# A change to a kernel

A Trainium2 kernel in raw Bass. Each change is traced through the code before it is run; then its result is given, and at the end why.

## The inputs

From the reference program:

~~~python
D_MODEL = 1024
BATCH = 1
SEQ = 1024
DEPTH = 1
D_MIX = 2 * D_MODEL
SSD_INNER = D_MIX // 2
SSD_HEAD_DIM = 64
SSD_HEADS = SSD_INNER // SSD_HEAD_DIM
SSD_GROUPS = 2
SSD_HEADS_PER_GROUP = SSD_HEADS // SSD_GROUPS
SSD_STATE = 128
CONV_WIDTH = 4
CONV_DIM = SSD_INNER + 2 * SSD_GROUPS * SSD_STATE
CHUNK = 128
POOL_WINDOWS = (2, 4, 8, 16)
POOL_WIDTH = D_MIX - SSD_INNER
POOL_GROUP_DIM = POOL_WIDTH // len(POOL_WINDOWS)
IN_PROJ_DIM = SSD_INNER + CONV_DIM + SSD_HEADS + POOL_WIDTH
MEM_LEN = 256
XATTN_HEADS = 4
XATTN_HEAD_DIM = D_MODEL // XATTN_HEADS
D_FF = int(math.ceil((8 * D_MODEL / 3) / 256) * 256)
EPS = 1e-6
DEPTH_2 = 2
GRID_W = 64
Q_BLOCK = 128
HEAD_DIM = 64
ROPE_THETA = 10000.0
A_HEADS = 8
A_KV_HEADS = 2
A_GROUPS = A_HEADS // A_KV_HEADS
A_Q = A_HEADS * HEAD_DIM
A_KV = A_KV_HEADS * HEAD_DIM
A_OUT = A_Q
B_HEADS = 8
B_NOPE = 64
B_ROPE = 32
B_V = 64
B_Q_LORA = 256
B_KV_LORA = 128
B_OUT = B_HEADS * B_V
C_HEADS = 16
C_KV_HEADS = 4
WINDOW = 128
def setup_inputs(seed=0):
    out = dict(first_inputs(seed))
    for name, value in second_inputs(seed + 1).items():
        if name != "x":
            out[name + "_2"] = value
    return out
def setup_inputs(seed=0):
    import zlib
    import numpy as np
    out = dict(_drawn_inputs(seed))
    spreads = {}
    factors = {'mix_norm': 2.966,
     'conv_b': 3.408,
     'd_skip': 8.0,
     'ssd_norm': 5.334,
     'pool_scale': 5.722,
     'xattn_norm': 8.0,
     'mem_norm': 8.0,
     'ffn_norm': 5.015,
     'final_norm': 2.715,
     'norm_w_2': 8.0,
     'ada_b_2': 4.521,
     'a_q_norm_2': 8.0,
     'a_k_norm_2': 8.0,
     'b_q_lora_norm_2': 8.0,
     'b_kv_lora_norm_2': 8.0,
     'b_w_uq_2': 3.525,
     'b_w_uk_2': 3.68,
     'c_sink_2': 8.0,
     'final_norm_2': 2.834}
    for name, (base, spread) in spreads.items():
        noise = np.random.default_rng([zlib.crc32(name.encode()), seed]).standard_normal(out[name].shape)
        drawn = base * np.exp(spread * noise) if base else spread * noise
        out[name] = __import__('jax').numpy.asarray(drawn.astype(out[name].dtype))
    for name, factor in factors.items():
        out[name] = (out[name] * factor).astype(out[name].dtype)
    return out
~~~

## The kernel

This version passes the check below. Parts that the changes do not touch are left out, as marked.

~~~python
import numpy as np
import concourse.bass as bass
from concourse import mybir
from concourse.alu_op_type import AluOpType as ALU
ACT = mybir.ActivationFunctionType
F32 = mybir.dt.float32
F32R = mybir.dt.float32r
AX = mybir.AxisListType.X
S = 1024
D = 1024
EPS = 1e-6
FF = 2816
# ... lines 13 to 20 left out
    def up(self, key=None):
        self.n += self.by
        if key is not None:
            assert self.table.get(key, self.n) == self.n, key
            self.table[key] = self.n
        return self.sem, self.by
    def to(self, key):
        return self.sem, self.table.get(key, 1) if self.sem is None else self.table[key]
# ... lines 29 to 31 left out
    def wait_ge(self, sem, value):
        return self
    def then_inc(self, sem, by):
        return self
# ... lines 36 to 82 left out
class Kernel:
    def __init__(self, dr, sb, ps):
        self.dr, self.sb, self.P, self.T = dr, sb, ps, sb["T"]
        self.H, self.XH, self.XL = sb["H"], sb["XH"], sb["XL"]
        self.AH, self.AL = sb["AH"], sb["AL"]
        self.order, self.no, self.end, self.count, self.tiles, self.ring = [], {}, {}, {}, {}, 0
# ... lines 89 to 91 left out
    def vec(self, name, i=0, rows=slice(0, 128)):
        a = VECS[name][0]
        return self.sb["vecs"][rows, a + i:a + i + 1]
    def con(self, name, rows=slice(0, 128)):
        a, z = CONSTS[name]
        return self.sb["consts"][rows, a:z]
# ... lines 98 to 100 left out
    def slabs(self, stage, aps, width=128, pairs=(0, 1, 2), whole=False):
        j = 0
        for n, ap in enumerate(aps):
            i = self.no[stage, n] = len(self.order)
# ... lines 105 to 113 left out
    def slab(self, name, ap, end):
        self.no[name] = len(self.order)
        self.end[len(self.order)] = end
        self.order.append(ap)
    def declare(self):
        dr = self.dr
        def cols(w, c0, c1, rows=None):
            v = w if rows is None else w[rows[0] * 128:rows[1] * 128, :]
            return v[:, c0:c1].rearrange("(k p) n -> p k n", p=128)
        def run(w, c0, n, rows=None):
            return [cols(w, c0 + 128 * j, c0 + 128 * j + 128, rows) for j in range(n)]
# ... lines 125 to 137 left out
        self.slabs("z2", run(w_in, 768, 2))
        self.slabs("so", run(w_out, 0, 8, (0, 8)))
# ... lines 140 to 177 left out
    def sp_weights(self, e, upto):
        for i in range(self.loaded, min(upto, len(self.order))):
            ap = self.order[i]
            kb, n = ap.shape[1], ap.shape[2]
            if i > 1:
                e.wait_ge(*self.s.w_lo.to(i - 2))
            dst = self.sb["wf"][i % 2][:, 0:kb * n].rearrange("p (k n) -> p k n", k=kb)
            e.dma_start(dst, ap).then_inc(*self.s.w[i % 2].up(i))
            self.loaded = i + 1
    def act_weights(self, e, i):
        if i < len(self.order):
            m = self.order[i].shape[1] * self.order[i].shape[2]
            e.wait_ge(*self.s.w[i % 2].to(i))
            if i > 1:
                e.wait_ge(*self.s.mm.to(self.end[i - 2]))
            e.activation(self.sb["wh"][i % 2][:, 0:m], self.sb["wf"][i % 2][:, 0:m],
                         ACT.Copy).then_inc(*self.s.w_hi.up(i))
# ... lines 195 to 212 left out
    def tile(self, stage, j, tokens=S):
        slot, m = self.tiles[stage, j]
        return self.P[slot][0:m, 0:tokens]
    def pe_linear(self, e, stage, xh, xl, ready, emptied, tokens=S, width=128, between=None):
        j = 0
        for n in range(self.count[stage][0]):
            i = self.no[stage, n]
# ... lines 220 to 241 left out
    def pe_linear_t(self, e, stage, xh, xl, blocks, emptied):
        for j in range(self.count[stage][0]):
            i = self.no[stage, j]
# ... lines 245 to 257 left out
    def act_tiles(self, e, stage, empty, between=None):
        for j in range(self.count[stage][1]):
            if (stage, j) in self.last_of:
                self.act_weights(e, self.last_of[stage, j] + 2)
            if between and j in between:
                between[j](e)
            empty(e, j)
# ... lines 265 to 334 left out
    def sp_start(self, e):
        e.dma_start(self.sb["vecs"][:, :], self.dr["vecs"]).then_inc(*self.s.vecs.up("in"))
        e.dma_start(self.sb["consts"][:, :], self.dr["consts"]).then_inc(*self.s.consts.up("in"))
        self.sp_weights(e, 2)
        for j in range(8):
            e.dma_start(self.H[:, j, :], self.dr["xT"][:, j, :]).then_inc(*self.s.h[j].up("x"))
    def act_start(self, e):
# ... lines 342 to 344 left out
        self.act_weights(e, 0)
        self.act_weights(e, 1)
# ... lines 347 to 372 left out
    def act_z0(self, e):
        def empty(e, j):
            for i in {0: (), 1: (0, 1)}.get(j, (j,)):
                e.wait_ge(*self.s.dve.to(("z", i)))
                q = self.T[i % 3]
                e.activation(q, q, ACT.Silu).then_inc(*self.s.act.up(("z", i)))
                e.wait_ge(*self.s.act.here())
                e.dma_start(self.dr["gT"][:, i, :], q).then_inc(*self.s.g[i].up("out"))
# ... lines 381 to 385 left out
        self.act_tiles(e, "z0", empty, between)
    def dve_z0(self, e):
        def gate(e, i):
            e.wait_ge(*self.s.mm.to(("z0", i)))
            e.wait_ge(*self.s.act.to(("n0", "r")))
            if i > 1:
                e.wait_ge(*self.s.lo.to(("x1", 3 if i == 2 else 7)))
            e.tensor_tensor(self.T[i % 3], self.tile("z0", i), self.T[3], ALU.mult).then_inc(*self.s.dve.up(("z", i)))
# ... lines 394 to 397 left out
        def empty(e, j):
            for i in {0: (), 1: (0, 1)}.get(j, (j,)):
                gate(e, i)
# ... lines 401 to 418 left out
        sb = self.sb
# ... lines 420 to 437 left out
    def act_pool(self, e):
        sb = self.sb
        e.wait_ge(*self.s.dve.to("pool"))
        def v(g):
# ... lines 442 to 452 left out
            self.act_tiles(e, ("v", g), empty)
        def mix(g):
# ... lines 455 to 464 left out
            self.act_tiles(e, ("mix", g), empty)
        v(0)
        for g in range(4):
# ... lines 468 to 470 left out
            if g:
                self.act_tiles(e, ("po", g - 1), lambda e, t: None)
    def dve_pool(self, e):
        sb = self.sb
# ... lines 475 to 533 left out
    def act_z1(self, e):
        e.wait_ge(*self.s.lo.to(("y", 3, 1)))
        def empty(e, j):
            e.wait_ge(*self.s.mm.to(("z1", j)))
            e.activation(self.T[0], self.tile("z1", j), ACT.Silu).then_inc(*self.s.act.up(("z", 5)))
            e.wait_ge(*self.s.act.here())
            e.dma_start(self.dr["gT"][:, 5, :], self.T[0]).then_inc(*self.s.g[5].up("out"))
        self.act_tiles(e, "z1", empty)
        self.act_tiles(e, ("po", 3), lambda e, t: None)
# ... lines 543 to 551 left out
        for j in range(8):
            e.dma_start(self.H[:, j, :], self.dr["hT"][:, j, :]).then_inc(*self.s.h[j].up(name))
    def pe_conv(self, e):
        self.pe_linear(e, "dt", self.XH, self.XL, self.x1_ready, lambda j: [(self.s.act, "dt")])
        between = {3: self.pe_mem_norm, 10: self.pe_dt_tokens}
        self.pe_linear(e, "conv", self.XH, self.XL, self.x1_ready, lambda n: [(self.s.act, ("ct", n))], between=between)
        self.pe_linear(e, "z2", self.XH, self.XL, self.x1_ready, lambda j: [(self.s.act, ("z", 6 + j))])
    def act_conv(self, e):
        sb = self.sb
        e.wait_ge(*self.s.dve.to("conv"))
        def dt(e, j):
            e.wait_ge(*self.s.mm.to(("dt", 0)))
            e.activation(sb["DT"][:, :], self.tile("dt", 0), ACT.Identity,
                         bias=self.vec("dt_bias", rows=slice(0, 16))).then_inc(*self.s.act.up("dt"))
        def end(e, n):
            j = 8 + n if n < 4 else n - 4
            e.wait_ge(*self.s.dve.to(("ca", n)))
            if j < 8:
                e.activation(sb["XS"][:, j, :], sb["conv_a"][:, :], ACT.Silu,
                             bias=self.vec("conv_b", j)).then_inc(*self.s.act.up(("xs", j)))
            else:
                e.activation(sb["BC"][:, j - 8, :], sb["conv_a"][:, :], ACT.Silu,
                             bias=self.vec("conv_b", j)).then_inc(*self.s.act.up(("bc", j - 8)))
        def empty(e, n):
            e.wait_ge(*self.s.mm.to(("conv", n)))
            if n > 1:
                e.wait_ge(*self.s.dve.to(("ca", n - 2)))
            e.activation(sb["conv_t"][n % 2][:, 3:1027], self.tile("conv", n),
                         ACT.Copy).then_inc(*self.s.act.up(("ct", n)))
            if n:
                end(e, n - 1)
        between = {2: self.act_mem_squares, 3: self.act_mem_norm, 4: self.act_softplus, 6: self.act_dt_end,
                   8: self.act_dt_sums, 10: self.act_dt_tokens}
        self.act_tiles(e, "dt", dt)
        self.act_tiles(e, "conv", empty, between)
        self.act_decay(e, 0)
# ... lines 588 to 601 stand in the diff
        e.wait_ge(*self.s.dve.here())
        e.memset(sb["conv_t"][0][:, 0:3], 0.0).then_inc(*self.s.dve.up())
        e.memset(sb["conv_t"][1][:, 0:3], 0.0).then_inc(*self.s.dve.up("conv"))
        def empty(e, n):
            j, c, CA = (8 + n if n < 4 else n - 4), sb["conv_t"][n % 2], sb["conv_a"][:, :]
            if n:
                e.wait_ge(*self.s.act.to(("bc", n - 1) if n < 5 else ("xs", n - 5)))
            e.wait_ge(*self.s.act.to(("ct", n)))
            e.tensor_scalar(CA, c[:, 0:1024], self.vec("conv_w", 4 * j), None, ALU.mult).then_inc(*self.s.dve.up())
            for i in range(1, 4):
                e.wait_ge(*self.s.dve.here())
                e.scalar_tensor_tensor(out=CA, in0=c[:, i:1024 + i], scalar=self.vec("conv_w", 4 * j + i), in1=CA,
                                       op0=ALU.mult,
                                       op1=ALU.add).then_inc(*self.s.dve.up(("ca", n) if i == 3 else None))
        between = {3: self.dve_mem_norm, 4: self.dve_softplus, 5: self.dve_dt_log, 6: self.dve_dt_end,
                   7: self.dve_dt_sums, 9: self.dve_dt_diagonals}
        self.dve_tiles(e, "dt", lambda e, j: None)
        self.dve_tiles(e, "conv", empty, between)
        self.dve_tiles(e, "z2", lambda e, j: None)
    def sp_conv(self, e):
        self.sp_weights(e, self.no["conv", 4])
        self.sp_spill(e, "spill1", lambda j: [(self.s.dve, ("po", 3, j))])
        for j in range(8):
            e.wait_ge(*self.s.h[j].to("spill1"))
        e.dma_start(self.sb["ME0"][:, :, :], self.dr["memT"]).then_inc(*self.s.me.up("in"))
# ... lines 627 to 635 stand in the diff
        self.sp_rows(e, 3)
        self.sp_weights(e, self.no["so", 2])
    def act_mem_squares(self, e):
        for j in range(8):
            e.wait_ge(*self.s.h[j].to("spill1"))
        e.wait_ge(*self.s.me.to("in"))
        e.activation(self.sb["MQ"][:, :, :], self.sb["ME0"][:, :, :], ACT.Square).then_inc(*self.s.act.up("msq"))
    def mq(self):
        return self.sb["MQ"][:, :, :].rearrange("p k t -> p (k t)")
    def pe_mem_norm(self, e):
        self.pe_rstd(e, "nm", self.mq(), self.s.act.to("msq"), m=2, kb=8)
    def act_mem_norm(self, e):
        self.act_rstd(e, "nm", self.sb["MR"][:, :], m=2)
        e.wait_ge(*self.s.dve.to("mem"))
        for k in range(8):
            x = self.sb["ME0"][:, k, :]
            e.activation(x, x, ACT.Copy, scale=self.vec("mem_norm", k)).then_inc(*self.s.act.up("mem" if k == 7 else None))
    def dve_mem_norm(self, e):
        self.dve_rstd(e, "nm", self.mq(), m=2)
        ME = self.sb["ME0"][:, :, :]
        e.wait_ge(*self.s.act.to(("nm", "r")))
        e.tensor_tensor(ME, ME, self.sb["MR"][:, :].unsqueeze(1).to_broadcast([128, 8, 256]),
                        ALU.mult).then_inc(*self.s.dve.up("mem"))
    def act_softplus(self, e):
        q1, q2, q3, _ = self.sb["dtq"]
        e.wait_ge(*self.s.me.to("out"))
        e.activation(self.sb["DTX"][:, :], self.sb["DT"][:, :], ACT.Copy).then_inc(*self.s.act.up("dtx"))
        e.wait_ge(*self.s.dve.to("abs"))
        e.activation(q1, q1, ACT.Exp, scale=-1.0).then_inc(*self.s.act.up("exp"))
        e.wait_ge(*self.s.dve.to("one+"))
        e.activation(q3, q2, ACT.Ln).then_inc(*self.s.act.up("ln"))
    def dve_softplus(self, e):
        q1, q2, _, _ = self.sb["dtq"]
        DX = self.sb["DTX"][:, :]
        e.wait_ge(*self.s.act.to("dtx"))
        e.scalar_tensor_tensor(out=q1, in0=DX, scalar=-1.0, in1=DX, op0=ALU.mult,
# ... lines 672 to 674 left out
    def dve_dt_log(self, e):
        _, q2, _, q4 = self.sb["dtq"]
        e.wait_ge(*self.s.act.to("ln"))
        e.tensor_scalar(q2, q2, -1.0, None, ALU.add).then_inc(*self.s.dve.up())
        e.wait_ge(*self.s.dve.here())
        e.tensor_scalar(q4, q2, 0.0, None, ALU.is_equal).then_inc(*self.s.dve.up())
        e.wait_ge(*self.s.dve.here())
        e.tensor_tensor(q2, q2, q4, ALU.add).then_inc(*self.s.dve.up())
        e.wait_ge(*self.s.dve.here())
        e.reciprocal(q2, q2).then_inc(*self.s.dve.up())
    def dve_dt_end(self, e):
        q1, q2, q3, q4 = self.sb["dtq"]
        DX = self.sb["DTX"][:, :]
        for out, a, b, op in ((q3, q3, q1, ALU.mult), (q3, q3, q2, ALU.mult), (q4, q4, q1, ALU.mult),
                              (q3, q3, q4, ALU.add)):
            e.wait_ge(*self.s.dve.here())
            e.tensor_tensor(out, a, b, op).then_inc(*self.s.dve.up())
        e.wait_ge(*self.s.dve.here())
        e.scalar_tensor_tensor(out=DX, in0=DX, scalar=0.0, in1=q3, op0=ALU.max,
                               op1=ALU.add).then_inc(*self.s.dve.up("dt"))
    def act_dt_end(self, e):
        e.activation(self.sb["A1"][:, :], self.vec("a_log", rows=slice(0, 16)), ACT.Exp).then_inc(*self.s.act.up("a"))
    def dve_dt_sums(self, e):
        q1 = self.sb["dtq"][0]
        e.wait_ge(*self.s.act.to("a"))
        e.wait_ge(*self.s.dve.to("dt"))
        e.tensor_scalar(q1, self.sb["DTX"][:, :], self.sb["A1"][:, 0:1], -1.0, ALU.mult,
                        ALU.mult).then_inc(*self.s.dve.up())
        e.wait_ge(*self.s.dve.here())
        for c in range(8):
            cs = slice(128 * c, 128 * c + 128)
            e.tensor_tensor_scan(self.sb["ACS"][:, cs], self.con("ones", slice(0, 16)), q1[:, cs], 0.0, ALU.mult,
                                 ALU.add).then_inc(*self.s.dve.up("acs" if c == 7 else None))
    def act_dt_sums(self, e):
        ACS, DEC = self.sb["ACS"], self.sb["DEC"]
        rows, ea = self.sb["dtw"]
# ... lines 711 to 717 stand in the diff
                         scale=-1.0).then_inc(*self.s.act.up())
        e.activation(self.sb["CD"][:, :], ACS[:, 127:1024:128], ACT.Exp).then_inc(*self.s.act.up("dec"))
# ... lines 720 to 726 stand in the diff
        e.tensor_tensor(dd, self.sb["CD"][:, :].unsqueeze(2).to_broadcast([16, 8, 16]),
                        self.sb["consts"][0:16, 0:16].unsqueeze(1).to_broadcast([16, 8, 16]),
                        ALU.mult).then_inc(*self.s.dve.up("dd"))
    def pe_dt_tokens(self, e):
        p3 = self.P[3]
        self.pe_place(e, 3)
        e.wait_ge(*self.s.dve.to("dd"))
        e.wait_ge(*self.s.act.to("ea"))
        for i, src in enumerate((self.sb["DTX"], self.sb["DEC"], self.sb["dtw"][1], self.sb["ACS"])):
            for c in range(8):
                o = (0, 128, 512, 384)[i] + 16 * c
                self.turn(e, p3[:, o:o + 16], src[:, 128 * c:128 * c + 128])
        e.matmul(p3[:, 256:384], self.con("ones", slice(0, 16)), self.sb["dtq"][3][:, 0:128], start=True,
                 stop=True).then_inc(*self.s.mm.up("tokens"))
        self.emptied[3] = [(self.s.act, "tokens")]
    def act_dt_tokens(self, e):
        p3 = self.P[3]
        e.wait_ge(*self.s.mm.to("tokens"))
        e.activation(self.sb["TOK"][:, 0:256], p3[:, 0:256], ACT.Copy).then_inc(*self.s.act.up())
        e.activation(self.sb["TOK"][:, 256:384], p3[:, 512:640], ACT.Copy).then_inc(*self.s.act.up())
        e.activation(self.sb["AT"][:, :], p3[:, 384:512], ACT.Copy).then_inc(*self.s.act.up())
        e.activation(self.sb["CDB"][:, :], p3[:, 256:368], ACT.Copy).then_inc(*self.s.act.up("tokens"))
    ROWS = (0, 1, 2, 3, 4, 0, 1, 4)
    def rows_of(self, n):
        return self.sb["RM"][self.ROWS[n]]
    def hd(self, ap):
        return ap.rearrange("p (h d) -> p h d", d=64)
    def tok(self, i, c):
        t = self.sb["TOK"][:, :].rearrange("p (i c h) -> p i c h", i=3, c=8)
        return t[:, i, c, :].unsqueeze(2).to_broadcast([128, 16, 64])
    def sp_ssd(self, e):
        s = self.s
        e.wait_ge(*s.mm.to(("z2", 1)))
        self.sp_rows(e, 4)
        for j in range(8):
            e.wait_ge(*s.g[j].to("out"))
            e.dma_start(self.sb["GZ"][:, j, :], self.dr["gT"][:, j, :]).then_inc(*s.gl[j].up("in"))
# ... lines 764 to 783 left out
        sb, s = self.sb, self.s
        pt, pb, pm, py = self.P
# ... lines 786 to 848 left out
        sb, s = self.sb, self.s
# ... lines 850 to 861 left out
    def act_decay(self, e, n):
        RM = self.rows_of(n)
        e.wait_ge(*self.s.r[self.ROWS[n]].to(n))
# ... lines 865 to 874 left out
        sb, s = self.sb, self.s
# ... lines 876 to 903 left out
    def dve_ssd(self, e):
        sb, s = self.sb, self.s
        pt, pb, pm, py = self.P
        XS, ST = sb["XS"], sb["ST"][:, :]
        def weigh(n, g):
            x = self.rows_of(n)[:, 8 * g:8 * g + 8, :]
            cb = pb[:, 768 + 128 * g:896 + 128 * g].unsqueeze(1).to_broadcast([128, 8, 128])
            e.wait_ge(*s.act.to(("exp", n, g)))
            e.wait_ge(*s.dve.to(("cb", n)))
            e.tensor_tensor(x, x, cb, ALU.mult).then_inc(*s.dve.up(("wgh", n, g)))
        def back(c):
            x = XS[:, :, 128 * c:128 * c + 128]
            e.wait_ge(*s.mm.to(("back", c)))
            e.wait_ge(*s.pool.to(("skip", c)))
            e.tensor_tensor(x, pt.rearrange("p (j l) -> p j l", j=8), x, ALU.add).then_inc(*s.dve.up(("bk", c)))
            if c == 7:
                e.wait_ge(*s.dve.here())
                e.tensor_tensor(x, x, self.sb["GZ"][:, :, 896:1024], ALU.mult).then_inc(*s.dve.up(("zx", 7)))
        e.wait_ge(*s.act.to("tokens"))
        for c in range(-1, 8):
            n, YT = c + 1, self.T[2 + c % 2]
            if n < 8:
                e.wait_ge(*s.mm.to(("tx", n)))
                if n > 1:
                    e.wait_ge(*s.mm.to(("in", n - 2, 1)))
                    e.wait_ge(*s.pool.to(("xd", n - 2)))
                e.tensor_tensor(self.hd(sb["XC"][n % 2][:, :]), self.hd(pt), self.tok(0, n),
                                ALU.mult).then_inc(*s.dve.up(("xc", n)))
                e.wait_ge(*s.mm.to(("cb", n)))
                if n:
                    e.wait_ge(*s.dve.to(("wgh", n - 1, 1)))
                e.tensor_tensor(pb[:, 768:1024].rearrange("p (g l) -> p g l", g=2),
                                pb[:, 512:768].rearrange("p (g l) -> p g l", g=2),
                                self.con("causal").unsqueeze(1).to_broadcast([128, 2, 128]),
                                ALU.mult).then_inc(*s.dve.up(("cb", n)))
            if c > 0:
                e.wait_ge(*s.mm.to(("off", c)))
# ... lines 941 to 947 stand in the diff
                weigh(n, 1)
            if c > 0:
                e.wait_ge(*s.mm.to(("in", c, 1)))
                e.wait_ge(*s.dve.to(("yt", c)))
                e.tensor_tensor(YT, py, YT, ALU.add).then_inc(*s.dve.up(("y", c)))
            if 0 <= c < 7:
                e.wait_ge(*s.mm.to(("st", c)))
                if c:
                    e.wait_ge(*s.pool.to(("stm", c)))
                    e.tensor_tensor(ST, pm, sb["STM"][:, :], ALU.add).then_inc(*s.dve.up(("st", c)))
                else:
                    e.tensor_copy(ST, pm).then_inc(*s.dve.up(("st", c)))
            if c > 0:
                back(c - 1)
        back(7)
    def sp_ssd_out(self, e):
        self.sp_weights(e, self.no["q", 4])
    def pe_ssd_out(self, e):
        between = {1: lambda e: self.pe_roots(e, "n1", self.T[2], self.s.dve.to(("n1", "sum", 7))),
                   2: lambda e: self.pe_spread(e, "n1", self.T[2])}
        self.pe_linear(e, "so", self.XH, self.XL, lambda k: [(self.s.lo, ("o", k))],
                       lambda j: [(self.s.dve, ("so", j))], between=between)
    def act_ssd_out(self, e):
        XS = self.sb["XS"]
        e.wait_ge(*self.s.pool.to(("zx", 6)))
        e.wait_ge(*self.s.dve.to(("zx", 7)))
        for j in range(8):
            e.activation(self.XH[:, j, :], XS[:, j, :], ACT.Copy,
                         scale=self.vec("ssd_norm", j)).then_inc(*self.s.hi.up(("o", j)))
        for j in range(8):
            self.act_square(e, "n1", j, XS[:, j, :])
        def empty(e, j):
            for i in {0: (), 1: (), 2: (0, 1, 2)}.get(j, (j,)):
                e.wait_ge(*self.s.dve.to(("h1", i)))
                self.act_square(e, "n2", i, self.H[:, i, :])
                e.activation(self.AH[:, i, :], self.H[:, i, :], ACT.Copy,
# ... lines 984 to 986 left out
        self.act_tiles(e, "so", empty, between)
# ... lines 988 to 991 left out
    def dve_ssd_out(self, e):
# ... lines 993 to 997 left out
        def empty(e, j):
            for i in {0: (), 1: (), 2: (0, 1, 2)}.get(j, (j,)):
                x = self.sb["TMP"][i % 2]
                e.wait_ge(*self.s.mm.to(("so", i)))
                e.wait_ge(*self.s.act.to(("n1", "r")))
                e.tensor_tensor(x, self.tile("so", i), self.T[3], ALU.mult).then_inc(*self.s.dve.up(("so", i)))
# ... lines 1004 to 1010 left out
        self.dve_tiles(e, "so", empty, between)
    def sp_memory(self, e):
# ... lines 1013 to 1015 left out
        self.sp_weights(e, self.no[("gu", 0), 0] + 2)
    def pe_memory(self, e):
        sb, s = self.sb, self.s
# ... lines 1019 to 1024 left out
    def act_memory(self, e):
        sb = self.sb
# ... lines 1027 to 1036 left out
        self.act_tiles(e, "q", query, {0: lambda e: self.act_rstd(e, "n2", self.T[3])})
# ... lines 1038 to 1043 left out
        self.act_tiles(e, "xk", key)
        self.act_tiles(e, "xv", value)
    def dve_memory(self, e):
        sb = self.sb
# ... lines 1048 to 1073 left out
        sb, s, P = self.sb, self.s, self.P
# ... lines 1075 to 1131 left out
        sb, s = self.sb, self.s
# ... lines 1133 to 1164 left out
        sb, s = self.sb, self.s
# ... lines 1166 to 1188 left out
    def act_xattn_out(self, e):
# ... lines 1190 to 1194 left out
        self.act_tiles(e, "wo", empty)
# ... lines 1196 to 1260 left out
    def sp_ffn(self, e):
# ... lines 1262 to 1264 left out
        for stage, j, step, _ in self.ffn_tiles():
            if (stage, j) in self.last_of:
                self.sp_weights(e, self.last_of[stage, j] + 4)
            if step is not None:
                self.sp_ada(e, step + 2)
        self.sp_weights(e, self.no["va", 0] + 1)
# ... lines 1271 to 1273 left out
        s, sb = self.s, self.sb
# ... lines 1275 to 1289 left out
    def act_ffn(self, e):
        s, T, a = self.s, self.T, VECS["c_2"][0]
        e.activation(self.sb["SC"][:, :], self.sb["vecs"][:, a:a + 8], ACT.Silu).then_inc(*s.act.up("sc"))
        def gate_up(n):
            def empty(e, j):
                k = j // 2
                if j % 2 == 0:
                    e.wait_ge(*s.dve.to(("gu", n, j)))
                    e.activation(T[1], T[1], ACT.Silu).then_inc(*s.act.up(("gu", n, j)))
# ... lines 1299 to 1303 left out
            self.act_tiles(e, ("gu", n), empty, {} if n else {0: lambda e: self.act_rstd(e, "n3", T[3])})
# ... lines 1305 to 1311 left out
        for n in range(LAST + 1):
            gate_up(n)
            if 0 < n < LAST:
                self.act_tiles(e, ("dn", n - 1), lambda e, j: None)
        self.act_tiles(e, ("dn", LAST), last)
    def dve_ffn(self, e):
        s, T, sb = self.s, self.T, self.sb
# ... lines 1319 to 1417 left out
    def sp_even(self, e):
# ... lines 1419 to 1421 left out
        self.sp_weights(e, self.no["rv", 0] + 2)
# ... lines 1423 to 1481 left out
        before = "va" if name == ("ka",) else ((("qa", name[1] - 1) if name[1] else ("ka",)), 1)
# ... lines 1483 to 1486 left out
        e.activation(self.T[0], p, ACT.Copy, scale=self.vec("a_q_norm_2" if name[0] == "qa" else "a_k_norm_2")).then_inc(
            *self.s.act.up((name, "x")))
# ... lines 1489 to 1565 left out
    def act_even(self, e):
        s, T = self.s, self.T
        def gate(e, j):
            e.wait_ge(*s.mm.to((("g", j), 0)))
            if j:
                e.wait_ge(*s.g[j - 1].to("even"))
            else:
                e.wait_ge(*s.dve.to(("lq", "y", 1)))
            if j == 2:
                e.wait_ge(*s.dve.to(("ck", "y", 0)))
            e.activation(T[3], self.tile(("g", j), 0), ACT.Copy).then_inc(*s.act.up((("g", j), "out")))
            e.wait_ge(*s.act.here())
            e.dma_start(self.dr["gT"][:, j, :], T[3]).then_inc(*s.g[j].up("even"))
# ... lines 1579 to 1585 left out
        self.act_tiles(e, "lq", lambda e, j: self.act_latent(e, "lq", j), {0: self.act_first_norm})
        self.act_tiles(e, "va", value, {0: lambda e: self.act_latent_root(e, "lq")})
        self.act_tiles(e, "ck", lambda e, j: self.act_latent(e, "ck", j), {0: lambda e: self.act_latent_end(e, "lq")})
        for stage in EVEN:
            task = self.BEHIND.get(stage)
            if stage[0] == "g":
                empty = lambda e, j, stage=stage: gate(e, stage[1])
# ... lines 1593 to 1604 left out
            self.act_tiles(e, stage, empty, behind and {0: behind})
# ... lines 1606 to 1625 left out
    def beside(self, n):
# ... lines 1627 to 1632 left out
        if h == 16:
            return {2: ("gate", 0), 3: ("gate", 1), 4: ("gate", 2), 5: ("gate", 3)}.get(i)
# ... lines 1635 to 1646 left out
        sb, h = self.sb, n // 8 % 8
# ... lines 1648 to 1674 left out
    def pe_attention(self, e):
# ... lines 1676 to 1721 left out
        def slab(name, g):
            i = self.no[name, g]
            e.wait_ge(*s.w_lo.to(i))
            return [w[:, 0] for w in self.halves(i)]
        def beside(n, job):
            u, kind = self.bank(n), job[0]
            o = self.pv(u)
            if kind in ("rope", "v", "q", "k"):
                wait(free[u])
            if kind == "rope":
# ... lines 1732 to 1740 left out
            elif kind == "v":
# ... lines 1742 to 1749 left out
            elif kind == "q":
# ... lines 1751 to 1759 left out
            elif kind == "k":
# ... lines 1761 to 1784 left out
    def act_attention(self, e):
        s, sb = self.s, self.sb
        scale_b = float(np.float32(96.0) ** np.float32(-0.5))
        y6, y7, rp = sb["O"][:, 6, :], sb["O"][:, 7, :], slice(64, 96)
        def beside(n, job):
            u, kind = self.bank(n), job[0]
            o = self.pv(u)
            if kind == "sum":
                e.wait_ge(*s.dve.to("keys"))
                e.activation(y6[rp, :], y6[0:32, :], ACT.Copy).then_inc(*s.act.up("keys"))
            elif kind == "key rope":
# ... lines 1796 to 1800 left out
            elif kind == "rope end":
                e.wait_ge(*s.dve.to(("queries", job[1])))
                e.activation(sb["RQH"][:, :], self.T[3], ACT.Copy).then_inc(*s.hi.up(job))
            elif kind == "v":
# ... lines 1805 to 1808 left out
            elif kind == "q":
# ... lines 1810 to 1813 left out
            elif kind == "k":
# ... lines 1815 to 1818 left out
            elif kind == "gate":
                j = job[1]
                e.wait_ge(*s.gl[j].to("back"))
                e.activation(sb["GA"][:, j, :], sb["GA"][:, j, :], ACT.Silu).then_inc(*s.act.up(("gate", j)))
        e.wait_ge(*s.lo.to((("qa", 3), 1)))
        e.activation(y7[0:64, :], sb["KR"][:, :], ACT.Copy).then_inc(*s.act.up("y7"))
        for n in range(134):
# ... lines 1826 to 1843 left out
            for i, position in self.WEIGHTS.items():
                if position == n:
                    self.act_weights(e, self.no[i])
# ... lines 1847 to 1854 left out
    def dve_attention(self, e):
        s, sb, KRT = self.s, self.sb, self.sb["KRT"]
        scale_b = float(np.float32(96.0) ** np.float32(-0.5))
        y6, y7, rp = sb["O"][:, 6, :], sb["O"][:, 7, :], slice(64, 96)
        def beside(n, job):
            u, kind = self.bank(n), job[0]
            o = self.pv(u)
            if kind == "cos":
                e.wait_ge(*s.rt.to("in"))
                e.tensor_tensor(y6[0:32, :], y7[0:32, :], KRT[0:32, 0, :], ALU.mult).then_inc(*s.dve.up())
            elif kind == "sin":
                e.tensor_tensor(y7[0:32, :], y7[32:64, :], KRT[32:64, 1, :], ALU.mult).then_inc(*s.dve.up("sin"))
            elif kind == "sum":
                e.wait_ge(*s.dve.to("sin"))
                e.tensor_tensor(y6[0:32, :], y6[0:32, :], y7[0:32, :], ALU.add).then_inc(*s.dve.up("keys"))
            elif kind == "key rope":
                kh, kl = sb["KB"][job[1]]
                self.dve_low(e, job, kl[rp, :], y6[rp, :], kh[rp, :])
            elif kind == "rope":
# ... lines 1874 to 1884 left out
            elif kind == "rope end":
# ... lines 1886 to 1889 left out
            elif kind == "v":
# ... lines 1891 to 1894 left out
            elif kind == "q":
# ... lines 1896 to 1905 left out
            elif kind == "k":
# ... lines 1907 to 1910 left out
            elif kind == "gate":
                self.dve_gate(e, job[1])
        for n in range(134):
# ... lines 1914 to 1931 left out
            for i, position in self.WEIGHTS.items():
                if position == n:
                    self.dve_weights(e, self.no[i])
# ... lines 1935 to 1946 left out
    def dve_gate(self, e, j):
        O = self.sb["O"][:, j, :]
        e.wait_ge(*self.s.act.to(("gate", j)))
        e.tensor_tensor(O, O, self.sb["GA"][:, j, :], ALU.mult).then_inc(*self.s.dve.up(("gate", j)))
    def sp_attention(self, e):
# ... lines 1952 to 1954 left out
        self.sp_weights(e, self.no["qk", 1] + 1)
        for h in range(8):
# ... lines 1957 to 1962 left out
            if h == 0:
                self.sp_weights(e, self.no["eo", 0] + 1)
            elif h == 3:
                self.sp_weights(e, self.no["eo", 1] + 1)
            elif h == 5:
                e.wait_ge(*s.mm.to(("pv", 47)))
                for j in range(4):
                    e.dma_start(self.sb["GA"][:, j, :], self.dr["gT"][:, j, :]).then_inc(*s.gl[j].up("back"))
        e.wait_ge(*s.mm.to(("bank", "q", 7, 1)))
        self.sp_reload(e, "back2")
    def sp_even_out(self, e):
        e.wait_ge(*self.s.mm.to(("s", 127)))
        for j in range(4, 8):
            e.dma_start(self.sb["GA"][:, j, :], self.dr["gT"][:, j, :]).then_inc(*self.s.gl[j].up("back"))
        self.sp_weights(e, self.no["vo", 0] + 3)
# ... lines 1978 to 1981 left out
    def act_even_out(self, e):
        s, GA = self.s, self.sb["GA"]
        for j in range(8):
            if j > 3:
                e.wait_ge(*s.gl[j].to("back"))
                e.activation(GA[:, j, :], GA[:, j, :], ACT.Silu).then_inc(*s.act.up(("gate", j)))
            e.wait_ge(*s.dve.to(("gate", j)))
# ... lines 1989 to 1992 left out
        self.act_tiles(e, "eo", empty)
# ... lines 1994 to 2011 left out
    def sp_odd(self, e):
        self.sp_spill(e, "spill3", lambda j: [(self.s.dve, ("h5", j))])
        self.sp_weights(e, self.no["oo", 0] + 2)
# ... lines 2015 to 2035 left out
    def act_odd(self, e):
        s, T, sb = self.s, self.T, self.sb
# ... lines 2038 to 2041 left out
        def both(stage, before, scale):
# ... lines 2043 to 2066 left out
            self.act_tiles(e, stage, empty)
        def gate(e, j):
            e.wait_ge(*s.mm.to(("go", j)))
            if j > 1:
                e.wait_ge(*s.g[j - 2].to("odd"))
            else:
                e.wait_ge(*s.lo.to(("qo", 6 + j, 1)))
            e.activation(T[j % 2], self.tile("go", j), ACT.Silu).then_inc(*s.act.up(("go", j)))
            e.wait_ge(*s.act.here())
            e.dma_start(self.dr["gT"][:, j, :], T[j % 2]).then_inc(*s.g[j].up("odd"))
        self.act_tiles(e, "vo", value)
        both("ko", None, 1.0)
        both("qo", "ko", 0.125)
        self.act_tiles(e, "go", gate)
# ... lines 2081 to 2088 left out
        s, T, sb = self.s, self.T, self.sb
# ... lines 2090 to 2129 left out
    def sp_windowed(self, e):
# ... lines 2131 to 2133 left out
        for j in range(4):
# ... lines 2135 to 2137 left out
            e.dma_start(self.T[j], self.dr["gT"][:, j, :]).then_inc(*s.gl[j].up("end"))
# ... lines 2139 to 2142 left out
        for j in range(4, 8):
            e.wait_ge(*s.lo.to(("oo", j - 4)))
            e.dma_start(self.T[j % 4], self.dr["gT"][:, j, :]).then_inc(*s.gl[j].up("end"))
    def pe_windowed(self, e):
        s, sb, P = self.s, self.sb, self.P
# ... lines 2148 to 2207 left out
        s, sb = self.s, self.sb
# ... lines 2209 to 2244 left out
        s, sb = self.s, self.sb
# ... lines 2246 to 2279 left out
    def act_odd_out(self, e):
# ... lines 2281 to 2287 left out
        self.act_tiles(e, "oo", empty)
        self.act_rstd(e, "n6", self.T[3])
    def dve_odd_out(self, e):
        s, T = self.s, self.T
# ... lines 2292 to 2302 left out
    def sp_odd_out(self, e):
        self.sp_weights(e, len(self.order))
# ... lines 2305 to 2384 left out
def places(nc):
# ... lines 2386 to 2389 left out
        at[name] = o
        o += n
    fill = {name: 0 for name in size}
    def put(name, region, off, shape, dt):
        n = int(np.prod(shape[1:])) * 4
        if off is None:
            off = fill[region]
        assert off % 32 == 0 and off + n <= size[region], (name, off, n)
        fill[region] = (off + n + 31) // 32 * 32
        return nc.alloc_sbuf_tensor_at(name, shape, dt, offset=at[region] + off)
    sb = {}
    sb["H"] = put("H", "H", 0, [128, 8, S], F32)
    sb["XH"] = put("XH", "X", 0, [128, 8, S], F32R)
    sb["XL"] = put("XL", "X", 32 * K, [128, 8, S], F32R)
    sb["wf"] = [put(f"wf{i}", "W", 4 * K * i, [128, 1024], F32) for i in range(2)]
    sb["wh"] = [put(f"wh{i}", "W", 8 * K + 8 * K * i, [128, 1024], F32R) for i in range(2)]
    sb["wl"] = [put(f"wl{i}", "W", 12 * K + 8 * K * i, [128, 1024], F32R) for i in range(2)]
    sb["T"] = [put(f"T{i}", "T", 4 * K * i, [128, 1024], F32)[:, :] for i in range(4)]
    for name, n, dt in (("vecs", NVEC, F32), ("consts", NCONST, F32), ("identr", 128, F32R), ("AT", 128, F32),
                        ("MOD", 48, F32), ("SC", 8, F32), ("GM", 8, F32), ("RS", 40, F32), ("STAT", 16, F32), ("TOK", 384, F32)):
        sb[name] = put(name, "C", None, [128, n], dt)
    sb["WST"] = [put(f"WST{i}", "C", None, [128, 8], F32) for i in range(4)]
    sb["pool_t"] = [put(f"pt{i}", "T", 4160 * i, [128, 1040], F32) for i in range(3)]
    sb["pool_y"] = put("pool_y", "T", 12480, [128, 1024], F32)
    for i, name in enumerate(("DH", "DL", "YH", "YL")):
        sb[name] = [put(f"{name}{j}", "A", 16 * K * i + 8 * K * j, [128, 2, S], F32R) for j in range(2)]
    sb["RAWH"], sb["RAWL"] = (put(f"RAW{i}", "A", 32 * K * i, [128, 8, S], F32R) for i in range(2))
    sb["conv_t"] = [put(f"CT{i}", "T", 4128 * i, [128, 1027], F32) for i in range(2)]
    sb["conv_a"] = put("CA", "T", 8256, [128, 1024], F32)
    sb["DT"] = put("DT", "T", 8256 + 4096, [16, 1024], F32)
    sb["XS"] = put("XS", "A", 0, [128, 8, S], F32)
    sb["BC"] = put("BC", "A", 32 * K, [128, 4, S], F32)
    sb["RM"] = [put(f"RM{i}", *place, [128, 16, 128], F32) for i, place in enumerate(
        (("A", 48 * K), ("A", 56 * K), ("H", 0), ("H", 8 * K), ("X", 0)))]
    for i, name in enumerate(("XC", "XD")):
        sb[name] = [put(f"{name}{u}", "X", 8 * K + 8 * K * i + 4 * K * u, [128, 1024], F32) for u in range(2)]
# ... lines 2426 to 2432 stand in the diff
        sb[name] = put(name, "H", 4 * K * i, [16, 1024], F32)
    q = [put(f"dtq{i}", "H", (12 + 4 * i) * K, [128, 1024], F32) for i in range(4)]
    sb["dtq"] = [q[1][0:16, :], q[2][0:16, :], q[3][0:16, :], q[0][0:16, :]]
    sb["dtw"] = [q[2][64:80, :], q[3][64:80, :]]
    sb["GZ"] = put("GZ", "X", 32 * K, [128, 8, S], F32)
    sb["ME0"] = put("ME0", "H", 0, [128, 8, 256], F32)
    sb["MQ"] = put("MQ", "H", 8 * K, [128, 8, 256], F32)
    sb["MR"] = put("MR", "H", 16 * K, [128, 256], F32)
    sb["AH"], sb["AL"] = (put(f"AQ{i}", "A", 32 * K * i, [128, 8, S], F32R) for i in range(2))
    sb["TMP"] = [put(f"TMP{i}", "A", (60, 28)[i] * K, [128, 1024], F32)[:, :] for i in range(2)]
    sb["MF"] = put("MF", "T", 4 * K, [128, 2048], F32)
    sb["MMH"], sb["MML"] = (put(f"MM{i}", "A", 8 * K * i, [128, 8, 256], F32R) for i in range(2))
    sb["KTH"], sb["KTL"] = (put(f"KT{i}", "A", 16 * K + 8 * K * i, [128, 8, 256], F32R) for i in range(2))
    sb["VMH"], sb["VML"] = (put(f"VM{i}", "A", 32 * K + 8 * K * i, [128, 2, 1024], F32R) for i in range(2))
    sb["xPTH"] = [put(f"xPTH{i}", "T", 4 * K * i, [128, 2, 256], F32R) for i in range(2)]
    sb["xPTL"] = [put(f"xPTL{i}", "T", 4 * K * i + 2 * K, [128, 2, 256], F32R) for i in range(2)]
    sb["xP"] = [put(f"xP{i}", "T", 8 * K + 2 * K * i, [128, 2, 256], F32)[:, :, :] for i in range(3)]
    sb["FHA"], sb["FLA"] = (put(f"FF{i}", "X", 24 * K * i, [128, 6, S], F32R) for i in range(2))
    sb["FH"], sb["FL"] = ([t[:, 3 * i:3 * i + 3, :] for i in range(2)] for t in (sb["FHA"], sb["FLA"]))
    sb["AW"] = [put(f"AW{i}", "X", 48 * K + 4 * K * i, [128, 1024], F32)[:, :] for i in range(2)]
    sb["AA"] = put("AA", "X", 56 * K, [128, 1024], F32)
    sb["ACC2"] = put("ACC2", "X", 60 * K, [128, 1024], F32)
    sb["QS"] = [put(f"QS{i}", "A", 4 * K * i, [128, S], F32R) for i in range(8)]
    sb["QSF"] = [put(f"QSF{i}", "A", 4 * K * i, [128, S], F32) for i in range(3)]
    sb["KH2"] = [put(f"KH2{i}", "A", 32 * K + 4 * K * i, [128, S], F32R) for i in range(2)]
    sb["KL2"] = [put(f"KL2{i}", "A", 40 * K + 4 * K * i, [128, S], F32R) for i in range(2)]
    sb["VA"] = put("VA", "A", 48 * K, [128, 8, 2, 128], F32R)
    sb["AXIAL"] = put("AXIAL", "A", 56 * K, [128, 2, S], F32)
    sb["CQH"], sb["CQL"] = (put(f"CQ{i}", "H", 8 * K * i, [128, 2, S], F32R) for i in range(2))
    sb["CKH"], sb["CKL"] = (put(f"CK{i}", "H", 16 * K + 4 * K * i, [128, 1, S], F32R) for i in range(2))
    sb["KRT"] = put("KRT", "H", 24 * K, [128, 2, S], F32)
    sb["KR"] = put("KR", "H", 24 * K, [64, S], F32)
    sb["PTH"] = [put(f"PTH{i}", "X", 16 * K * i, [128, 8, 256], F32R) for i in range(2)]
    sb["PTL"] = [put(f"PTL{i}", "X", 16 * K * i + 8 * K, [128, 8, 256], F32R) for i in range(2)]
    sb["O"] = put("O", "X", 32 * K, [128, 8, S], F32)
    sb["VB"] = [put(f"VB{i}", "A", 32 * K * i, [128, 8, 4, 128], F32R) for i in range(2)]
    sb["QB"] = [[put(f"QB{i}{j}", "A", 16 * K + 8 * K * i + 4 * K * j, [96, S], F32R) for j in range(2)]
                for i in range(2)]
    sb["KB"] = [[put(f"KB{i}{j}", "A", 56 * K - 8 * K * i + 4 * K * j, [96, S], F32R) for j in range(2)]
                for i in range(2)]
    sb["RQH"] = put("RQH", "X", 60 * K, [128, S], F32R)
    sb["RQL"] = put("RQL", "T", 12 * K, [128, S], F32R)
    sb["GA"] = put("GA", "A", 0, [128, 8, S], F32)
    sb["Q2"] = [put(f"Q2{i}", "A", 4 * K * i, [128, S], F32R) for i in range(16)]
    sb["K2H"] = [put(f"K2H{i}", "H", 4 * K * i, [128, S], F32R) for i in range(4)]
    sb["K2L"] = [put(f"K2L{i}", "H", 16 * K + 4 * K * i, [128, S], F32R) for i in range(4)]
    sb["V2"] = [[put(f"V2{i}{j}", "X", 8 * K * i + 4 * K * j, [128, 8, 2, 64], F32R) for j in range(2)]
                for i in range(2)]
    sb["WPH"] = [put(f"WPH{i}", "X", 16 * K + 6 * K * i, [128, 2, 3, 128], F32R) for i in range(2)]
    sb["WPL"] = [put(f"WPL{i}", "X", 19 * K + 6 * K * i, [128, 2, 3, 128], F32R) for i in range(2)]
    at_ = lambda i: 28 * K + 3104 * i
    sb["WS"] = [put(f"WS{i}", "X", at_(i), [128, 2, 386], F32)[:, :, :] for i in range(3)]
    sb["BH"] = [put(f"BH{i}", "X", at_(3 + i), [128, 2, 388], F32R) for i in range(2)]
    sb["BF"] = [put(f"BF{i}", "X", at_(5 + i), [128, 2, 388], F32) for i in range(2)]
    sb["BL"] = [put(f"BL{i}", "X", at_(5 + i), [128, 2, 388], F32R) for i in range(2)]
    sb["O2"] = [put(f"O2{i}", *(("A", 8 * K * (i - 1)) if i else ("X", 60 * K)), [128, S], F32) for i in range(8)]
    return sb
def program(nc, dram):
    dr = dict(dram)
    fold = lambda ap: ap.rearrange("(k p) t -> p k t", p=128)
    for name in ("xT", "memT", "yT"):
        dr[name] = fold(dram[name])
    for name in ("w_in", "w_out_mix", "w_q", "w_kv", "w_o", "w_gate_up", "w_down"):
        dr[name] = dram[name][0]
    for name in ("even_w_in", "even_w_out", "odd_w_in", "odd_w_out"):
        dr[name] = dram[name + "_2"][0]
    dr["pool_w"] = [dram["pool_w"][0, g] for g in range(4)]
    dr["ada_w"] = [dram["ada_w_2"][i] for i in range(2)]
    for name in ("w_rv", "w_qk"):
        dr[name] = [dram[name][g] for g in range(2)]
# ... lines 2503 to 2509 stand in the diff
    k = Kernel(dr, sb, ps)
    k.s = Signals(None, k.tables)
    for run in (k.sync, k.scalar, k.vector, k.gpsimd, k.tensor):
        run(Paper())
    k.s = Signals(nc, k.tables)
    with nc.Block() as block:
        block.sync(k.sync)
        block.scalar(k.scalar)
        block.vector(k.vector)
        block.gpsimd(k.gpsimd)
        block.tensor(k.tensor)
def column(v):
    return np.ascontiguousarray(v.reshape(-1, 128).T)
def rows16(v):
    out = np.zeros((128, 1), np.float32)
    out[0:16, 0] = v.reshape(16)
    return out
def lay_vecs(x):
    parts = {}
    for name in ("mix_norm", "ssd_norm", "pool_scale", "xattn_norm", "mem_norm", "ffn_norm", "final_norm", "conv_b",
                 "c_2", "norm_w_2", "ada_b_2", "b_q_lora_norm_2", "b_kv_lora_norm_2", "final_norm_2"):
        parts[name] = column(x[name])
    parts["conv_w"] = x["conv_w"].reshape(4, 12, 128).transpose(2, 1, 0).reshape(128, 48)
    parts["dt_bias"], parts["a_log"] = rows16(x["dt_bias"]), rows16(x["a_log"])
    parts["d_skip"] = column(np.repeat(x["d_skip"].reshape(16), 64))
    parts["a_q_norm_2"], parts["a_k_norm_2"] = (column(np.tile(x[n].reshape(64), 2)) for n in
                                                ("a_q_norm_2", "a_k_norm_2"))
    parts["c_sink_2"] = np.tile(x["c_sink_2"].reshape(1, 16), (128, 1))
    out = np.zeros((128, NVEC), np.float32)
    for name, (a, z) in VECS.items():
        out[:, a:z] = parts[name]
    return out
def lay_consts():
    f = np.float32
    p = np.arange(128)
    c = {"ident": np.eye(128), "ones": np.ones((128, 128)), "causal": p[None, :] >= p[:, None],
# ... lines 2546 to 2562 left out
    rope_b = np.stack([np.cos(turn(S)), np.sin(turn(S)) * sign], axis=1).astype(f)
# ... lines 2564 to 2587 left out
def kernel(**inputs):
# ... lines 2589 to 2592 left out
    dram = {n: nc.dram_tensor(n, a.shape, F32, kind="ExternalInput").ap() for n, a in arrays.items()}
    dram["yT"] = nc.dram_tensor("yT", [D, S], F32, kind="ExternalOutput").ap()
# ... lines 2595 to 2597 left out
~~~

## The check

Each version is built for the chip and then run in the instruction-level simulator with its race detector on. The run must end, and the outputs must be finite and agree with the reference within bounds. A version can fail by a data race, a semaphore race, a deadlock, NaN or inf, wrong values, a read of memory that it has not written, or a refusal by the build. The simulator fills memory that was never written with NaN and refuses most reads of bytes that still belong to an earlier tile. The race detector takes semaphore waits and drains, with what follows from them, as order. Queue order serves between TensorE's matmuls and transposes, except in the row-tile case below; on another engine it does not order a compute instruction's write after an earlier compute instruction's read, whatever the distance. It also counts as data races, when nothing orders them, two engines on one PSUM bank and 32-partition quadrant, reads included; two matmuls from different row tiles of one tiling mode into one bank and quadrant; and two Pool instructions in which different Q7 cores both read or both write the same 16 partitions, the cores being counted from each operand's start partition. A wait on an engine's compute instruction covers its earlier compute instructions. Most reads of SBUF or PSUM bytes last written under another tensor's name are refused, padding included.

## Change 1, to the kernel above

~~~diff
--- before.py
+++ after.py
@@ -588,14 +588,15 @@
         end(e, 11)
         def gate(e, j):
             e.wait_ge(*self.s.mm.to(("z2", j)))
-            if j:
-                e.wait_ge(*self.s.g[6].to("out"))
-            else:
+            x = sb["ZG"][j][:, :]
+            if j == 0:
                 e.wait_ge(*self.s.act.to("dtx"))
-            e.activation(sb["ZG"][:, :], self.tile("z2", j), ACT.Silu).then_inc(*self.s.act.up(("z", 6 + j)))
+            e.activation(x, self.tile("z2", j), ACT.Silu).then_inc(*self.s.act.up(("z", 6 + j)))
             e.wait_ge(*self.s.act.here())
-            e.dma_start(self.dr["gT"][:, 6 + j, :], sb["ZG"][:, :]).then_inc(*self.s.g[6 + j].up("out"))
-        self.act_tiles(e, "z2", gate)
+            e.dma_start(self.dr["gT"][:, 6 + j, :], x).then_inc(*self.s.g[6 + j].up("out"))
+            self.act_weights(e, self.no["so", j])
+        for j in range(2):
+            gate(e, j)
     def dve_conv(self, e):
         sb = self.sb
         e.wait_ge(*self.s.g[5].to("out"))
@@ -627,9 +628,10 @@
         self.sp_weights(e, self.no["conv", 7])
         e.wait_ge(*self.s.act.to("mem"))
         e.dma_start(self.dr["mT"], self.sb["ME0"][:, :, :]).then_inc(*self.s.me.up("out"))
-        self.sp_weights(e, self.no["so", 0])
+        self.sp_weights(e, self.no["z2", 0])
         e.wait_ge(*self.s.dt.to("rows"))
         self.sp_rows(e, 0)
+        self.sp_weights(e, self.no["so", 0])
         self.sp_rows(e, 1)
         e.wait_ge(*self.s.mm.to("tokens"))
         self.sp_rows(e, 2)
@@ -711,7 +713,8 @@
         e.wait_ge(*self.s.dve.to("acs"))
         e.activation(rows, ACS[:, :], ACT.Copy, scale=-1.0).then_inc(*self.s.act.up("rows"))
         e.wait_ge(*self.s.act.to("rows"))
-        e.dma_start(self.dr["aT"], rows).then_inc(*self.s.dt.up("rows"))
+        e.dma_start(self.dr["aT"].rearrange("n h t -> h n t"),
+                    rows.rearrange("h (n t) -> h n t", n=8)).then_inc(*self.s.dt.up("rows"))
         for c in range(8):
             cs = slice(128 * c, 128 * c + 128)
             e.activation(DEC[:, cs], ACS[:, cs], ACT.Exp, bias=ACS[:, 128 * c + 127:128 * c + 128],
@@ -720,7 +723,7 @@
         e.activation(ea, ACS[:, :], ACT.Exp).then_inc(*self.s.act.up("ea"))
     def sp_rows(self, e, n):
         e.dma_start(self.rows_of(n)[:, :, :],
-                    self.dr["aT"][:, 128 * n:128 * n + 128].partition_broadcast(128)).then_inc(*self.s.r[self.ROWS[n]].up(n))
+                    self.dr["aT"][n].partition_broadcast(128)).then_inc(*self.s.r[self.ROWS[n]].up(n))
     def dve_dt_diagonals(self, e):
         dd = self.sb["dtq"][3][:, 0:128].rearrange("h (c g) -> h c g", c=8)
         e.wait_ge(*self.s.act.to("dec"))
@@ -941,7 +944,7 @@
                 if c > 1:
                     e.wait_ge(*s.mm.to(("back", c - 2)))
                 else:
-                    e.wait_ge(*s.g[7].to("out"))
+                    e.wait_ge(*s.g[6].to("out"))
                 e.tensor_tensor(self.hd(YT), self.hd(pm), self.tok(2, c), ALU.mult).then_inc(*s.dve.up(("yt", c)))
             if n < 8:
                 weigh(n, 0)
@@ -2426,7 +2429,7 @@
     for i, name in enumerate(("ST", "STM")):
         sb[name] = put(name, "X", 24 * K + 4 * K * i, [128, 1024], F32)
     sb["BT"] = [put(f"BT{i}", "T", K * i, [128, 256], F32) for i in range(2)]
-    sb["ZG"] = put("ZG", "T", 8256 + 4096, [128, 1024], F32)
+    sb["ZG"] = [put(f"ZG{i}", "T", (8256 + 4096, 4096)[i], [128, 1024], F32) for i in range(2)]
     sb["CDB"] = put("CDB", "T", 8256 + 8192, [128, 112], F32)
     sb["CD"], sb["A1"] = put("CD", "H", 31 * K, [16, 8], F32), put("A1", "H", 31 * K + 512, [16, 1], F32)
     for i, name in enumerate(("DTX", "ACS", "DEC")):
@@ -2503,7 +2506,7 @@
     dr["w_kr"] = dram["w_kr"]
     dr["hT"] = nc.dram_tensor("scratch_h", [128, 8, S], F32, kind="Internal").ap()
     dr["mT"] = nc.dram_tensor("scratch_m", [128, 8, 256], F32, kind="Internal").ap()
-    dr["aT"] = nc.dram_tensor("scratch_a", [16, S], F32, kind="Internal").ap()
+    dr["aT"] = nc.dram_tensor("scratch_a", [8, 16, 128], F32, kind="Internal").ap()
     dr["gT"] = nc.dram_tensor("scratch_g", [128, 8, S], F32, kind="Internal").ap()
     sb = places(nc)
     ps = [nc.alloc_psum_tensor(f"P{i}", [128, 1024], F32)[:, :] for i in range(4)]
~~~

### Trace

1. Hunks in order.
- `act_conv`: `ZG` becomes two buffers. The gate-1 wait on `g[6]` goes, `act_tiles("z2")` is replaced by a plain loop, and `act_weights(no["so", j])` now follows each gate.
- `sp_conv`: slabs z2 0 and 1 load after `sp_rows(0)` instead of before the wait on `dt`.
- `act_dt_sums` and `sp_rows`: scratch `aT` is stored as [8,16,128].
- `dve_ssd`: the c = 1 wait goes from `g[7]` to `g[6]`.
- `places`: ZG0 sits at T+12352 and ZG1 at T+4096.
- `program`: the `aT` shape changes.

2. T bytes: CT0 0..4108, CT1 4128..8236, CA 8256..12352, DT and ZG0 12352..16448, CDB from 16448, ZG1 4096..8192, BT0/BT1 0..2048. T[1] is 4096..8192, T[2] 8192..12288, T[3] 12288..16384. ZG1 lies over the last 12 bytes of CT0 and most of CT1. Offset 4096 is a multiple of 32, and the region end does not move.

3. Can gate 1 overwrite CT1 while it is still read? CT1's last reader is the Vector chain of n = 11, ending in `up(("ca", n) ...)`; CT0's is n = 10, earlier on that engine. `end(e, 11)` stands before both gates and does `e.wait_ge(*self.s.dve.to(("ca", n)))` with n = 11. That covers ca 10, the memsets, and the ACT `ct` writes that the chain waited for. The overlap is ordered by that wait.

4. Does gate 0 still have its order? ZG0 lies over DT, last read by the `DTX` copy that raises `dtx`; the wait stays under `if j == 0`. ZG0 ends at 16448, exactly where CDB begins. Gate 1 no longer writes ZG0, so the removed `g[6]` wait has no bytes left to protect. Each DMA follows `act.here()`, so its source has landed. `x` is a full [128,1024] fp32 AP matching `gT[:, 6 + j, :]`. The Silu reads a PSUM tile after `mm ("z2", j)`.

5. Which accesses lost cover with `g[7]` in `dve_ssd`? At c = 1, YT is `self.T[2 + 1]`, bytes 12288..16384. It meets ZG0 (DMA g[6]) and CA's last 64 bytes. `g[6] "out"` ends the ZG0 read. That DMA was issued after a wait on ACT's own count, which covers `end(e, 11)`, the last CA reader. At c = 2, YT is T[2], 8192..12288, and ZG1 stops at 8192. CT1's tail 8192..8236 was read by Vector before ca 11, which ACT awaited before g[6]. T[2]'s CA bytes have the same cover. So no YT write touches ZG1.

6. Did `g[7]` also cover a PSUM bank that ACT reads in gate 1? Vector touches `pt` and `pb` only after the `mm` keys tx and cb, and PE's writes there must follow its emptied list; z2's entries are `(self.s.act, ("z", 6 + j))`. Vector's n = 0 and n = 1 work on `pt` and `pb` preceded the old wait anyway. At c = 1 it reads `pm` after `mm ("off", 1)`. The place where PE consumes the list is left out; it is unchanged.

7. Who next writes T[1] while DMA g[7] may read it? BT ends at 2048, YT uses T[2] and T[3], and the other SSD buffers placed in print lie in X, A, H or C. `sp_ssd` waits `s.g[j].to("out")` for j = 7 before loading `GZ[:, 7, :]`. `back(7)` multiplies by columns 896 to 1023 of every GZ block and raises zx 7, and `act_ssd_out` waits on `("zx", 7)` before the squares and later T use. The wait for `gl` that the Vector side relies on is not printed; it is untouched by the diff. A T[1] write hidden in the left-out SSD lines cannot be seen, and no printed line shows one.

8. Weight staging. `act_tiles` called `act_weights(last_of + 2)`; the order is z2 0, z2 1, so 0, so 1, declared in adjacent lines, so the indices agree with `no["so", 0]` and `no["so", 1]`. For so 0, `act_weights` waits for `w[i % 2].to(i)` and for `mm.to(end[i - 2])`, the end of z2 0, which gate 0 has already met. For so 1 the same holds with z2 1. Slabs z2 0 and z2 1 were converted at conv tiles 10 and 11. The printed `act_tiles` has no other side effect. Vector still runs `dve_tiles(e, "z2", ...)` for the low parts and only waits for these high parts.

9. Can the later ACT conversion lock? SP loads so 0 after rows 0 to 3, waiting for `tokens` and w_lo of z2 0. `tokens` comes from PE's `between` at conv 10, w_lo from Vector around conv tile 10. Neither needs gate 0 or so 0. PE's z2 tiles need only z2 weights and slots emptied by conv copies or gates. No cycle is found.

10. The SP reordering by hand. Conv 7..11 load first; conv 11 needs w_lo of conv 9, made at Vector tile 7. Then SP waits for `dt "rows"`, issued by ACT at conv tile 8 after `act_weights` of conv 10, which is loaded. It needs `acs`, Vector's `between` at 7. Then rows 0, then z2 0 (w_lo conv 10) and z2 1 (w_lo conv 11). ACT needs z2 0 at tile 10, and SP by then waits on nothing later. `act_decay(0)` needs r[0], issued earlier than before. No loop forms here either.

11. Is RM0 free at the earlier issue? RM0 is A 48K..56K, formerly YL0. BC ends at 48K, XS at 32K, ME0/MQ/MR are in H. YL's readers are the pool projections; SP's spill waits on `("po", 3, j)`, and ACT's tile-8 signal is far later. Rows 1 keep their place after z2 1; rows 2 and 3 keep `tokens`.

12. The `aT` layout. Store: destination [8,16,128] viewed h n t gives [16,8,128]; source [16,1024] split the same, with partitions 64..79 kept in dim 0, as the DMA page requires. Element (h, n, t) is column 128n + t. Load: `aT[n]` is [16,128], broadcast to [128,16,128], matching RM. For n = 0, 3 and 7 it names columns 0..127, 384..511 and 896..1023, as before. The inner run is at least 512 bytes and contiguous, fp32 throughout, and a source may repeat. SP waits for `dt "rows"` before the first read, so every block was written and has landed.

13. Semaphores: g[6] and g[7] are separate, each with one "out" increment of a DMA. r and dt keep their waits. The paper pass rebuilds the counts in the new issue order, so moved `w_hi` increments keep their index order.

14. Weighing: every printed overlap is ordered, data layouts agree, and no cycle appears. The riskiest new access is ZG1 written over CT1; `end(e, 11)`'s wait on ca 11 closes the front and `sp_ssd`'s g[7] wait with zx 7 the back. The residual risk is a T[1] use in omitted SSD code. The forecast is a pass.

Verdict before the run: it passes the check (chance of passing: 86 in 100).

### Result

The version passed the check. It also gave the right result on a Trainium2 chip.

## Why change 1 passed

A near version failed with a data race:

~~~text
RaceCondition: Single-core race (core 0)
WRITE(T2_60) without proper synchronization with prior op READ(ZG1_110) that updates s_g7 to 16, but this WRITE only waited on s_g7 >= 0. The prior op is SDMA packets on HWDGE queue of Activation (qActDynamicHW) engines 0,1,2,3,4,5,6,7,8,9,10,11,12,13,14,15 (#8 on engine 0).
Prior Instruction I-1473 : ACT DMACopy wait:S[s_act]>=108 out=[dt.float32@scratch_g_set+7168:[[8192, 128], [1, 1024]]] in=[dt.float32@ZG1_110_set:[[1024, 128], [1, 1024]]] queue=qActDynamicHW mode=Copy oob_is_err=True cce_op=AluOpType.bypass single_packet=False ant_dge_precooked=True  update:S[s_g7]+=16
[cut]
~~~

From that version to this one:

~~~diff
--- before.py
+++ after.py
@@ -2430,5 +2430,5 @@
         sb[name] = put(name, "X", 24 * K + 4 * K * i, [128, 1024], F32)
     sb["BT"] = [put(f"BT{i}", "T", K * i, [128, 256], F32) for i in range(2)]
-    sb["ZG"] = [put(f"ZG{i}", "T", (8256 + 4096, 4128)[i], [128, 1024], F32) for i in range(2)]
+    sb["ZG"] = [put(f"ZG{i}", "T", (8256 + 4096, 4096)[i], [128, 1024], F32) for i in range(2)]
     sb["CDB"] = put("CDB", "T", 8256 + 8192, [128, 112], F32)
     sb["CD"], sb["A1"] = put("CD", "H", 31 * K, [16, 8], F32), put("A1", "H", 31 * K + 512, [16, 1], F32)
~~~

The weak place is the end of ZG1. At c = 1 the `dve_ssd` wait is now only `e.wait_ge(*s.g[6].to("out"))`, and no write that is not ordered after `g[7]`'s completion may touch bytes that the `g[7]` DMA still reads.

In this version ZG1 occupies T bytes 4096 to 8192, exactly T[1]. YT alternates between T[3] (12288 to 16384) and T[2] (8192 to 12288). T[3] meets ZG0, whose DMA is `g[6]`; T[2] starts where ZG1 ends. The line that keeps this right is the offset 4096 in `sb["ZG"]`.

The near version differed only there: 4128 put ZG1 at 4128 to 8224, 32 bytes into T[2]. Its message names READ(ZG1_110), the DMA that raises s_g7 to 16, against WRITE(T2_60), which "only waited on s_g7 >= 0". The writing instruction is cut off. The printed candidate is the `("yt", 2)` write at c = 2, whose printed waits are `mm ("off", 2)` and `mm ("back", 0)`; the printed Vector code writes no YT at c = 0, so a left-out line that stores that chunk's result in T[2] is possible too.

The parent's `g[7]` wait stood ahead of the `("yt", 2)` write. The deciding rule comes from the code's byte ranges and from the message: a compute write over a DMA's source must be ordered after that DMA's completion. The DMA page agrees that only the full 16 shows completion. In front, `end(e, 11)` waits for `("ca", 11)` before ZG1 covers CT1. The chip run of this version was also right.

The trace in hindsight. Step 5 decided it: "ZG1 stops at 8192" is the boundary that the near version crossed by 32 bytes.

One side claim is false. Step 7 says "the other SSD buffers placed in print lie in X, A, H or C", but `CDB` is put in T, at 8256 + 8192 = 16448. It lies beyond T[1]'s end at 8192, so the conclusion stands.

Steps 6 and 7 rested partly on left-out lines: where PE uses its emptied list, and whether an omitted line of the state-space part writes T[1] early. The pass settles both doubts for the checker. It also settles steps 9 and 10 on deadlock.

To carry over. When a buffer is split in two and a later wait is narrowed to one half's DMA, compute the other half's end byte against every buffer written, on any engine, by a write that is not ordered after the other half's DMA.
